# A change to a kernel

A Trainium2 kernel in raw Bass. Each change is traced through the code before it is run; then its result is given, and at the end why.

## The inputs

From the reference program:

~~~python
D_MODEL = 1024
BATCH = 1
SEQ = 512
DEPTH = 2
HEAD_DIM = 64
ATTN_Q_HEADS = D_MODEL // (2 * HEAD_DIM)
ATTN_KV_HEADS = max(1, ATTN_Q_HEADS // 4)
RET_HEADS = D_MODEL // (2 * HEAD_DIM)
ATTN_WIDTH = ATTN_Q_HEADS * HEAD_DIM
KV_WIDTH = ATTN_KV_HEADS * HEAD_DIM
RET_WIDTH = RET_HEADS * HEAD_DIM
MIX_WIDTH = ATTN_WIDTH + RET_WIDTH
IN_SPLITS = (ATTN_WIDTH,
             ATTN_WIDTH + KV_WIDTH,
             ATTN_WIDTH + 2 * KV_WIDTH,
             ATTN_WIDTH + 2 * KV_WIDTH + RET_WIDTH,
             ATTN_WIDTH + 2 * KV_WIDTH + 2 * RET_WIDTH,
             ATTN_WIDTH + 2 * KV_WIDTH + 3 * RET_WIDTH)
IN_WIDTH = ATTN_WIDTH + 2 * KV_WIDTH + 4 * RET_WIDTH
WINDOW = 128
ATTN_BLOCK = 128
RET_CHUNK = 128
ROPE_THETA = 10000.0
RET_THETA = 10000.0
D_FF = ((8 * D_MODEL // 3 + 127) // 128) * 128
LN_EPS = 1e-5
GN_EPS = 1e-6
DEEPNORM_ALPHA = (2 * DEPTH) ** 0.25
DEEPNORM_BETA = (8 * DEPTH) ** -0.25
DEPTH_2 = 1
N_META = 16
A_HEADS = 4
A_DK = 64
def setup_inputs(seed=0):
    out = dict(first_inputs(seed))
    for name, value in second_inputs(seed + 1).items():
        if name != "x":
            out[name + "_2"] = value
    return out
def setup_inputs(seed=0):
    import zlib
    import numpy as np
    out = dict(_drawn_inputs(seed))
    spreads = {}
    factors = {'attn_sinks': 8.0,
     'ffn1_norm_2': 4.47,
     'a_q_norm_2': 5.986,
     'a_k_norm_2': 6.563,
     'a_subln_2': 7.926,
     'b_kv_norm_2': 8.0,
     'b_q_norm_2': 8.0,
     'ffn2_norm_2': 8.0}
    for name, (base, spread) in spreads.items():
        noise = np.random.default_rng([zlib.crc32(name.encode()), seed]).standard_normal(out[name].shape)
        drawn = base * np.exp(spread * noise) if base else spread * noise
        out[name] = __import__('jax').numpy.asarray(drawn.astype(out[name].dtype))
    for name, factor in factors.items():
        out[name] = (out[name] * factor).astype(out[name].dtype)
    return out
~~~

## The kernel

This version passes the check below. Parts that the changes do not touch are left out, as marked.

~~~python
from contextlib import ExitStack
import numpy as np
import concourse.bass as bass
from concourse import mybir
F32 = mybir.dt.float32
F32R = mybir.dt.float32r
ALU = mybir.AluOpType
ACT = mybir.ActivationFunctionType
AX = mybir.AxisListType
P = 128
BIG = 1.0e30
SEQ = 512
META = 16
LEN = META + SEQ
TOK = slice(META, LEN)
MET = slice(0, META)
MID = META + SEQ // 2
HALF = LEN // 2
D = 1024
KT = D // P
# ... lines 21 to 23 left out
HD = 64
# ... lines 25 to 44 left out
GROUP = 3
# ... lines 46 to 98 left out
class Signal:
# ... lines 100 to 102 left out
    def at(self, key):
        return self.sem, self.value[key]
    def inc(self, key):
        assert self.keys[self.told] == key, (self.keys[self.told], key)
        self.told += 1
        return self.sem, self.by
# ... lines 109 to 111 left out
    def inc(self):
        self.count += 1
        return self.sem, 1
# ... lines 115 to 119 left out
    def wait_ge(self, sem, value):
        if self.seen.get(id(sem), 0) < value:
            self.seen[id(sem)] = value
            self.eng.wait_ge(sem, value)
def pieces(matrix, col_tile, tiles, first=0):
# ... lines 125 to 128 left out
    for turn, (key, n) in enumerate(uses):
        at = min(range(count + 1 - n), key=lambda a: (max(age[a:a + n]), a))
# ... lines 131 to 134 left out
def weight_plan():
    plan, first = [], {}
    def ffn(name, gate, up, down):
        first[name] = len(plan)
# ... lines 139 to 144 left out
        first[name] = len(plan)
# ... lines 146 to 167 left out
    slot, before, ring = [], [], []
# ... lines 169 to 177 left out
def pool_pieces(plan, first):
    names = list(first)
    mine = set(u for u, p in enumerate(plan) if p[0] in ("b2_in", "b2_out"))
    for name in names:
        if name.startswith("mix_"):
            mine |= set(range(first[name] + WIDE_GROUP + 1, first[name] + IN_TILES_1, 2))
    return mine
def build(nc, t):
    ctx = ExitStack()
    with ctx:
        sb = lambda name, shape, dt=F32: ctx.enter_context(nc.sbuf_tensor(name, shape, dt))
# ... lines 189 to 191 left out
        def signal(name, keys, by=1):
            keys = list(keys)
            if name not in sems:
                sems[name] = [ctx.enter_context(nc.semaphore(name)), 0]
            sem, base = sems[name]
            sems[name][1] += by * len(keys)
            return Signal(sem, base, keys, by)
# ... lines 199 to 201 left out
        x = sb("x", [P, KT, LEN])
        x_hi = sb("x_hi", [P, KT, LEN], F32R)
        x_lo = sb("x_lo", [P, KT, LEN], F32R)
        w_raw = [sb(f"w_raw{i}", [P, PIECE * P]) for i in range(RAW_SLOTS)]
        w_hi = [sb(f"w_hi{i}", [P, PIECE * P], F32R) for i in range(SPLIT_SLOTS)]
        w_lo = [sb(f"w_lo{i}", [P, PIECE * P], F32R) for i in range(SPLIT_SLOTS)]
        hid = [sb(f"hid{i}", [P, LEN]) for i in range(2)]
        z_sum = sb("z_sum", [P, LEN])
        neg_mean = sb("neg_mean", [P, LEN])
        sq_sum = sb("sq_sum", [P, LEN])
        square = [sb(f"square{i}", [P, LEN]) for i in range(2)]
        ident = sb("ident", [P, P])
        ones = sb("ones", [P, P])
        half = sb("half", [P, P])
        pairs = sb("pairs", [P, 2])
# ... lines 217 to 222 stand in the diff
            for i in range(WIDE_GROUP - GROUP):
                w_hi.append(peek.enter_context(
                    nc.sbuf_tensor(f"own_hi{i}", [P, PIECE * P], F32R)))
                w_lo.append(peek.enter_context(
                    nc.sbuf_tensor(f"own_lo{i}", [P, PIECE * P], F32R)))
        gain_at = t["gain_at"]
        halves = lambda tile: tile.rearrange("p (a n) -> p a n", a=2)
        two_halves = lambda b: psum[:, b:b + 2, 0:HALF]
        def gain(name, k=0, n=1):
            return gains[:, gain_at[name] + k:gain_at[name] + k + n]
# ... lines 233 to 256 left out
        left = [[] for _ in range(8)]
# ... lines 258 to 267 left out
        def dve_split(until):
            while turn["dve"] <= min(until, len(plan) - 1):
# ... lines 270 to 275 left out
                nc.vector.tensor_tensor(
                    w_lo[s][:, 0:n], w_raw[r][:, 0:n], w_hi[s][:, 0:n].bitcast(F32),
                    ALU.subtract).then_inc(*w_low_dve.inc(u))
        def pool_split(until):
            while turn["pool"] <= min(until, len(plan) - 1):
                u = turn["pool"]
                turn["pool"] += 1
                if u not in on_pool:
                    continue
                n, r, s = plan[u][3] * P, u % RAW_SLOTS, slot[u]
                pool.wait_ge(*w_high.at(u))
                nc.gpsimd.tensor_tensor(
                    w_lo[s][:, 0:n], w_raw[r][:, 0:n], w_hi[s][:, 0:n].bitcast(F32),
                    ALU.subtract).then_inc(*w_low_pool.inc(u))
# ... lines 290 to 300 left out
        def pe_wait_banks(held):
            for sem, value in held:
                pe.wait_ge(sem, value)
        def pe_piece(u, outs, operand, first, final, ks=None):
# ... lines 305 to 335 left out
        def outs_of(bank, wide, cut=None, part=None):
            if wide:
                both = [(psum[:, bank, 0:HALF], slice(0, HALF)),
# ... lines 339 to 347 left out
        def pe_group(u0, wide, banks, entry, tiles=GROUP):
            entry.pe_begin()
            late = range(GROUP, tiles)
            order = [(0, range(min(tiles, GROUP))), (1, range(min(tiles, GROUP))), (0, late),
                     (1, late)] + [(k, range(tiles)) for k in range(2, KT)]
            def pe_high(part, k, members):
                hi, lo, hi_made, lo_made = x_operand(entry, part)(k)
                for x_part, made in ((hi, hi_made), (lo, lo_made)):
                    for i in members:
# ... lines 357 to 359 left out
                        first = k == 0 and x_part is hi and (wide or part != 1)
# ... lines 361 to 376 left out
        def ffn(tag, u0, wide, entry, leave, group=GROUP, prepare=None):
# ... lines 378 to 409 left out
            def ffn_pe():
                for i in range(group):
                    pe_wait_banks(held(i))
                pe_group(u0, wide, [bank(i) for i in range(group)], entry, group)
                for i in range(group, n_up):
                    if prepare and i in (10, 14):
                        prepare.pe((i - 10) // 4)
                    if leave.first_mean and i == 20:
                        leave.pe_first_mean()
                    pe_wait_banks(held(i))
                    pe_piece(u0 + i, outs_of(bank(i), wide), x_operand(entry, None),
                             True, True).then_inc(*w_used.inc(u0 + i))
                if not wide:
                    for b in (4, 5):
                        left[b] = [reader([j for j in range(n_up) if bank(j) == b][-1])]
                for m in range(KT - 1):
                    pe_wait_banks(held(n_up + m))
# ... lines 427 to 432 left out
                pe_wait_banks(held(n_up + KT - 1))
# ... lines 434 to 438 left out
                pe_wait_banks([] if wide else left[last_bank[1]])
# ... lines 440 to 443 left out
                done.then_inc(*w_used.inc(u))
                pe_piece(u + 1, outs, hidden, False, False).then_inc(*w_used.inc(u + 1))
                pe_piece(u + 2, outs, hidden, False, True).then_inc(*w_used.inc(u + 2))
            def ffn_act():
                act_split(u0 + group)
                for s in range(n_up + 3 * KT - 2):
                    act_split(u0 + s + AHEAD)
                    if prepare and s == 15:
# ... lines 452 to 457 stand in the diff
                    if s < n_up and s % 2 and entry.late:
                        act.wait_ge(*rooted.at(f))
                        nc.scalar.activation(hid[f % 2][:, cols], hid[f % 2][:, cols],
                                             ACT.Silu).then_inc(*silu.inc(f))
                    elif s < n_up and s % 2:
                        act.wait_ge(*w_used.at(u0 + 2 * f))
                        if f >= 2:
                            act.wait_ge(*h_low.at(f - 2))
# ... lines 466 to 471 left out
                    if s > n_up:
                        leave.act_after(*divmod(s - n_up, 3))
            def ffn_dve():
                dve_split(u0 + group)
                for s in range(n_up + 3 * KT - 2):
                    f = s // 2
                    if s > n_up and (s - n_up) % 3 == 0:
                        leave.dve_before((s - n_up) // 3, bank)
# ... lines 480 to 485 stand in the diff
                        dve.wait_ge(*silu.at(f - 1))
                        dve.wait_ge(*w_used.at(u0 + 2 * f - 1))
                        h = view(hid[(f - 1) % 2][:, cols])
                        made = nc.vector.tensor_tensor(h, h, product(bank(2 * f - 1)), ALU.mult)
                        if entry.late:
                            made.then_inc(*dve_own.inc())
                            dve.wait_ge(*dve_own.done())
                            h = hid[(f - 1) % 2][:, cols]
                            made = nc.vector.tensor_tensor(h, h, z_sum[:, cols], ALU.mult)
                        made.then_inc(*gated.inc(f - 1))
                    if 3 <= s <= n_up + 1 and s % 2:
                        f = (s - 3) // 2
                        dve.wait_ge(*h_high.at(f))
                        nc.vector.tensor_tensor(
                            h_lo[:, f, cols], hid[f % 2][:, cols],
                            h_hi[:, f, cols].bitcast(F32),
                            ALU.subtract).then_inc(*h_low.inc(f))
                    if entry.late and s < n_up and s % 2:
                        f = s // 2
                        dve.wait_ge(*w_used.at(u0 + 2 * f))
                        dve.wait_ge(*entry.inverse.at(1))
                        if f >= 2:
                            dve.wait_ge(*h_low.at(f - 2))
                        nc.vector.tensor_tensor(
                            view(hid[f % 2][:, cols]), product(bank(2 * f)),
                            view(z_sum[:, cols]), ALU.mult).then_inc(*rooted.inc(f))
# ... lines 512 to 522 left out
            if leave.first_mean:
                leave.pool_pair()
            pool_split(u0 + n_up + 3 * KT - 1)
            sp_load(u0 + n_up + 3 * KT - 1)
            for m in range(KT - (3 if wide else 4), KT - 1):
                for b in range(width):
                    left[bank(n_up + m) + b] = [leave.z.at(m)]
            for part in (0, 1):
                left[last_bank[part]] = [leave.z.at((KT - 1, part))]
            own.close()
            leave.finish()
        class Norm:
            def __init__(self, tag, wide, u_next, ends=True, splits=True, in_parts=False):
                self.tag, self.wide, self.u_next = tag, wide, u_next
                self.cut = HALF if wide else MID
                self.parts = (0, 1)
                begin = 0 if wide else META
                self.cols = (slice(begin, self.cut), slice(self.cut, LEN))
                self.all = slice(begin, LEN)
                both = [(k, p) for p in (0, 1) for k in range(KT)]
                if in_parts:
                    self.z = signal("z", both)
                    self.sq = signal("sq", both)
                    self.sq_total = signal("sq_total", [key for key in both if 0 < key[0] < KT - 1])
                elif ends:
                    last = [(KT - 1, 0), (KT - 1, 1)]
                    self.half_down = signal("half_down", [0])
# ... lines 550 to 556 stand in the diff
                    self.scaled = signal("scaled", both)
                if splits:
                    self.high = signal("x_high", both)
# ... lines 560 to 566 stand in the diff
                if (part, k) == (0, 1):
                    self.pe_late(1)
            def hi(self, k, part):
                return self.high.at((k, part))
            def lo(self, k, part):
                return self.low.at((k, part))
            def pe_sum(self, at, tile, part, start, stop):
                return nc.tensor.matmul(
                    psum[:, 6 + part, at:at + self.n(part)], ones[:], tile[:, self.cols[part]],
                    start=start, stop=stop, skip_group_check=True)
# ... lines 577 to 581 left out
            def act_ready(self):
                nc.scalar.activation(lam[:, 7:8], eps[:, 1:2], ACT.Sqrt).then_inc(*act_own.inc())
            def act_square(self, k):
                act.wait_ge(*self.z.at(k))
                if k == 0:
                    out = sq_sum
                else:
                    out = square[k % 2]
                    if k >= 3:
                        act.wait_ge(*self.sq_total.at(k - 2))
                nc.scalar.activation(out[:, self.all], x[:, k, self.all],
                                     ACT.Square).then_inc(*self.sq.inc(k))
            def act_square_last(self, part):
# ... lines 595 to 597 left out
                nc.scalar.activation(square[1][:, c], x[:, KT - 1, c],
                                     ACT.Square).then_inc(*self.sq.inc((KT - 1, part)))
            def pool_square(self, k):
# ... lines 601 to 603 left out
                nc.gpsimd.tensor_tensor(
                    sq_sum[:, self.all], sq_sum[:, self.all], square[k % 2][:, self.all],
                    ALU.add).then_inc(*self.sq_total.inc(k))
# ... lines 607 to 609 left out
            def act_square_part(self, k, part):
# ... lines 611 to 614 left out
                nc.scalar.activation((square[k % 2] if k else sq_sum)[:, c], x[:, k, c],
                                     ACT.Square).then_inc(*self.sq.inc((k, part)))
            def pool_squares_part(self, part):
                c = self.cols[part]
                for k in range(1, KT - 1):
# ... lines 620 to 622 left out
                    nc.gpsimd.tensor_tensor(
                        sq_sum[:, c], sq_sum[:, c], square[k % 2][:, c],
                        ALU.add).then_inc(*self.sq_total.inc((k, part)))
            def dve_low(self, k, part, value, made):
                c = self.cols[part]
                dve.wait_ge(*self.high.at((k, part)))
                if made is not None:
                    dve.wait_ge(*made)
                nc.vector.tensor_tensor(x_lo[:, k, c], value, x_hi[:, k, c].bitcast(F32),
                                        ALU.subtract).then_inc(*self.low.inc((k, part)))
# ... lines 633 to 637 left out
        class LayerNorm(Norm):
            def __init__(self, tag, scale, g, b, eps_col, u_next, splits=True, in_parts=False):
                Norm.__init__(self, tag, False, u_next, True, splits, in_parts)
                self.scale, self.g, self.b, self.eps_col = scale, g, b, eps_col
                both = [(k, p) for p in (0, 1) for k in range(KT)]
# ... lines 643 to 652 left out
            def pool_pair(self):
                pool.wait_ge(*self.x_before(0))
                pool.wait_ge(*self.x_before(1))
                nc.gpsimd.tensor_tensor(neg_mean[:, TOK], x[:, 0, TOK], x[:, 1, TOK],
                                        ALU.add).then_inc(*self.paired.inc(0))
# ... lines 658 to 661 left out
            def act_negate(self, product):
                act.wait_ge(*self.mean_summed.at(0))
                nc.scalar.mul(neg_mean[:, TOK], product,
                              -self.scale / (2 * P)).then_inc(*self.negated.inc(0))
            def dve_shift(self, m):
# ... lines 667 to 670 left out
                nc.vector.scalar_tensor_tensor(
                    x[:, m, TOK], x[:, m, TOK], self.scale, neg_mean[:, TOK],
                    ALU.mult, ALU.add).then_inc(*self.shifted.inc(m))
            def act_mean2(self, part):
                c, n = self.cols[part], self.n(part)
                act.wait_ge(*self.summed.at(part))
                nc.scalar.activation(neg_mean[:, c], psum[:, 6 + part, 0:n], ACT.Square,
                                     scale=1.0 / D).then_inc(*self.mean2.inc(part))
            def act_root(self, part):
                c = self.cols[part]
                act.wait_ge(*self.variance.at(part))
                nc.scalar.activation(
                    z_sum[:, c], z_sum[:, c], ACT.Sqrt,
                    bias=eps[:, self.eps_col:self.eps_col + 1]).then_inc(*self.root.inc(part))
            def act_out(self, k, part):
                c = self.cols[part]
                act.wait_ge(*self.scaled.at((k, part)))
                nc.scalar.activation(x_hi[:, k, c], x[:, k, c], ACT.Identity,
                                     bias=gain(self.b, k)).then_inc(*self.high.inc((k, part)))
                nc.scalar.activation(x[:, k, c], x[:, k, c], ACT.Identity,
                                     bias=gain(self.b, k)).then_inc(*self.moved.inc((k, part)))
# ... lines 692 to 709 left out
            def dve_variance(self, part):
                c, n = self.cols[part], self.n(part)
                dve.wait_ge(*self.mean2.at(part))
                nc.vector.scalar_tensor_tensor(
                    z_sum[:, c], psum[:, 6 + part, 256:256 + n], 1.0 / D, neg_mean[:, c],
                    ALU.mult, ALU.subtract).then_inc(*self.variance.inc(part))
            def dve_inverse(self, part):
                c = self.cols[part]
                dve.wait_ge(*self.root.at(part))
                nc.vector.reciprocal(z_sum[:, c], z_sum[:, c]).then_inc(*self.inverse.inc(part))
            def dve_centre(self, k, part):
                c, n = self.cols[part], self.n(part)
                dve.wait_ge(*self.inverse.at(part))
                nc.vector.scalar_tensor_tensor(
                    x[:, k, c], psum[:, 6 + part, 0:n], -1.0 / D, x[:, k, c],
                    ALU.mult, ALU.add).then_inc(*self.centred.inc((k, part)))
            def dve_scale(self, k, part):
                c = self.cols[part]
                dve.wait_ge(*self.centred.at((k, part)))
# ... lines 729 to 733 left out
            def dve_z_last(self, part):
                c = self.cols[part]
                dve.wait_ge(*self.last_done(part))
                nc.vector.tensor_tensor(x[:, KT - 1, c], x[:, KT - 1, c],
                                        self.last_product(part),
                                        ALU.add).then_inc(*self.z.inc((KT - 1, part)))
# ... lines 740 to 760 left out
            def finish_pool(self):
                self.pool_sums()
                pool_split(self.u_next + 3)
            def pe_late(self, part):
# ... lines 765 to 767 left out
                self.pe_sum(256, square[1], part, False,
                            True).then_inc(*self.summed.inc(part))
# ... lines 770 to 772 left out
        class FfnNorm(LayerNorm):
            first_mean = True
# ... lines 775 to 778 left out
            def pe_first_mean(self):
                pe_wait_banks(left[6])
                self.pe_mean(psum[:, 6, :])
                left[6] = [self.negated.at(0)]
            def act_first_mean(self):
                self.act_negate(psum[:, 6, :])
            def pe_after(self, m, p):
                pass
            def pe_last(self, part, at):
                if (part, at) == (1, 1):
                    pe.wait_ge(*self.total.at(KT - 2))
                    for p in (0, 1):
                        pe_wait_banks(left[6 + p])
# ... lines 792 to 800 left out
            def dve_before(self, m, bank):
# ... lines 802 to 804 left out
                nc.vector.tensor_tensor(
                    x[:, k, TOK], x[:, k, TOK], psum[:, bank(self.n_up + k), :],
                    ALU.add).then_inc(*self.z.inc(k))
            def dve_after(self, m, p):
                pass
            def pool_sums(self):
                for k in range(1, KT - 1):
                    pool.wait_ge(*self.z.at(k))
                    if k > 1:
                        pool.wait_ge(*self.total.at(k - 1))
                    nc.gpsimd.tensor_tensor(
                        z_sum[:, TOK], (x[:, 0] if k == 1 else z_sum)[:, TOK], x[:, k, TOK],
                        ALU.add).then_inc(*self.total.inc(k))
                    self.pool_square(k)
        class RmsNorm(Norm):
# ... lines 820 to 832 left out
            def pe_sums(self):
                pe.wait_ge(*self.sq_total.at(KT - 2))
                for p in (0, 1):
                    pe_wait_banks(left[6 + p])
# ... lines 837 to 842 left out
            def pe_late(self, part):
                pe.wait_ge(*self.sq.at((KT - 1, part)))
                self.pe_sum(0, square[1], part, False, True).then_inc(*self.summed.inc(part))
# ... lines 846 to 848 left out
            def dve_z(self, m, product, done):
# ... lines 850 to 852 left out
                nc.vector.scalar_tensor_tensor(view, product, self.scale, view, ALU.mult,
                                               ALU.add).then_inc(*self.z.inc(m))
# ... lines 855 to 859 left out
            def dve_z_last(self, part):
# ... lines 861 to 863 left out
                nc.vector.scalar_tensor_tensor(
                    x[:, KT - 1, c], self.last_product(part), self.scale, x[:, KT - 1, c],
                    ALU.mult, ALU.add).then_inc(*self.z.inc((KT - 1, part)))
            def act_root(self, part):
                act.wait_ge(*self.summed.at(part))
                nc.scalar.activation(
                    z_sum[:, self.cols[part]], psum[:, 6 + part, 0:self.n(part)], ACT.Sqrt,
                    bias=eps[:, 1:2], scale=1.0 / D).then_inc(*self.root.inc(part))
            def act_out(self, k, part):
                c = self.cols[part]
                act.wait_ge(*self.scaled.at((k, part)))
                nc.scalar.copy(x_hi[:, k, c], self.y[k % 4][:, c]).then_inc(
# ... lines 876 to 890 left out
            def dve_inverse(self, part):
                c = self.cols[part]
                dve.wait_ge(*self.root.at(part))
                nc.vector.reciprocal(z_sum[:, c], z_sum[:, c]).then_inc(*self.inverse.inc(part))
            def dve_scale(self, k, part):
                c = self.cols[part]
                dve.wait_ge(*self.inverse.at(part))
                nc.vector.scalar_tensor_tensor(
                    self.y[k % 4][:, c], x[:, k, c], gain(self.g, k), z_sum[:, c],
# ... lines 900 to 902 left out
            def finish_dve(self):
                order = [(k, p) for p in (0, 1) for k in range(KT)]
                self.dve_z_last(0)
                self.dve_inverse(0)
                for i, (k, part) in enumerate(order):
                    if (k, part) == (1, 0):
                        self.dve_z_last(1)
                    if (k, part) == (5, 0):
                        self.dve_inverse(1)
# ... lines 912 to 915 left out
            def finish_pool(self):
                self.pool_squares()
                pool_split(self.u_next + 3)
            def leave_banks(self):
                for part in (0, 1):
                    left[6 + part] = [self.root.at(part)]
        class LateRoot(RmsNorm):
            late = True
            def act_out(self, k, part):
                c = self.cols[part]
                act.wait_ge(*self.z.at((k, part)))
                act.wait_ge(*self.z.at((KT - 1, part)))
                nc.scalar.mul(x_hi[:, k, c], x[:, k, c], gain(self.g, k)).then_inc(
                    *self.high.inc((k, part)))
            def dve_lowered(self, k, part):
                c = self.cols[part]
                dve.wait_ge(*self.high.at((k, part)))
                nc.vector.scalar_tensor_tensor(
# ... lines 934 to 982 stand in the diff
                    if k == 4:
                        self.act_mean2(1)
                    self.act_out(k, 0)
                    if k == 4:
                        self.act_root(1)
# ... lines 988 to 1017 stand in the diff
        class Output(RmsNorm):
            def __init__(self, x_done):
                RmsNorm.__init__(self, "out", False, None, None, x_done, 0.5)
                self.stored = signal("stored", range(KT + 1), by=16)
            def pe_last(self, part, at):
                pass
            def act_after(self, m, p):
                pass
            def finish(self):
# ... lines 1027 to 1032 left out
                for part in (0, 1):
                    m, c = KT - 1, self.cols[part]
                    sp.wait_ge(*self.z.at((m, part)))
                    nc.sync.dma_start(t["out"][m * P:(m + 1) * P, c.start - META:c.stop - META],
                                      x[:, m, c]).then_inc(*self.stored.inc(m + part))
                sp.wait_ge(*self.stored.at(KT))
        class MixNorm(LayerNorm):
            def __init__(self, tag, g, b, u_next, u_out, x_done):
                LayerNorm.__init__(self, tag, ALPHA, g, b, 0, u_next, True, True)
                self.x_before, self.u_out, self.u_second = x_done, u_out, u_out + OUT_PAIRS
                both = [(k, p) for p in (0, 1) for k in range(KT)]
                self.z_first = signal("z_first", range(KT))
                self.left_sum = signal("left_sum", [key for key in both if 0 < key[0] < KT - 1])
            def dve_first(self, m, product):
                dve.wait_ge(*out_done.at((self.u_out + m // 2, m % 2)))
                dve.wait_ge(*self.shifted.at(m))
                nc.vector.tensor_tensor(x[:, m, TOK], x[:, m, TOK], product,
                                        ALU.add).then_inc(*self.z_first.inc(m))
            def product(self, m, part):
                return psum[:, self.bank(part * KT + m), 0:self.n(part)]
            def dve_second(self, m, part):
# ... lines 1054 to 1056 left out
                nc.vector.tensor_tensor(x[:, m, c], x[:, m, c], self.product(m, part),
                                        ALU.add).then_inc(*self.z.inc((m, part)))
                if 0 < m < KT - 1:
# ... lines 1060 to 1062 left out
                    nc.vector.tensor_tensor(
                        hid[0][:, c], (x[:, 0] if m == 1 else hid[0])[:, c], x[:, m, c],
                        ALU.add).then_inc(*self.left_sum.inc((m, part)))
            def pe_sums(self, part):
                pe.wait_ge(*self.left_sum.at((KT - 2, part)))
                pe_wait_banks(self.stat_banks[part])
# ... lines 1069 to 1072 left out
            def pe_within(self, part, k):
                if (part, k) == (0, 2):
                    self.pe_sums(1)
# ... lines 1076 to 1151 left out
        def mixer_1(layer, entry, leave):
# ... lines 1153 to 1155 left out
            tensor = lambda name, shape, dt=F32: own.enter_context(
                nc.sbuf_tensor(f"{name}_{layer}", shape, dt))
# ... lines 1158 to 1242 left out
            summed = signal("denom_sum", keys("denom"))
# ... lines 1244 to 1279 left out
            def pe_wait_side(step, item):
                at, before = banks[step, item]
                for bank, held in before:
                    if held is None:
                        pe_wait_banks(left[bank])
# ... lines 1285 to 1315 left out
            def mixer_pe():
                for i in range(WIDE_GROUP):
                    pe_wait_banks(left[i])
# ... lines 1319 to 1446 left out
            def mixer_act():
                for step, item in order:
# ... lines 1449 to 1477 left out
                    elif step == "exp":
# ... lines 1479 to 1481 left out
                        for a in range(4):
                            nc.scalar.activation(s[:, a, 0:width], s[:, a, 0:width], ACT.Exp,
                                                 bias=st[:, a:a + 1],
# ... lines 1485 to 1508 left out
                    elif step == "o_square":
# ... lines 1510 to 1512 left out
                        nc.scalar.activation(o_sq[:], o[item % 2], ACT.Square).then_inc(
                            *o_squared.inc(item))
                    elif step == "o_root":
                        act.wait_ge(*o_stat.at(item))
                        nc.scalar.activation(o_sq[:], psum[:, banks["r_stat", item][0], :],
                                             ACT.Sqrt, bias=eps[:, 1:2],
                                             scale=1.0 / HD).then_inc(*o_root.inc(item))
# ... lines 1520 to 1528 left out
                    elif step == "r_high":
                        act.wait_ge(*r_gated.at(item))
                        act.wait_ge(*w_used.at(u0 + IN_TILES_1 - 1))
                        nc.scalar.copy(x_hi[:, 4 + item, TOK], y_r[:, item, :]).then_inc(
# ... lines 1533 to 1535 left out
            def mixer_dve():
                dve.wait_ge(*tab_loaded.at(0))
                for step, item in order:
# ... lines 1539 to 1549 left out
                    elif step == "turned":
# ... lines 1551 to 1553 left out
                        nc.vector.tensor_tensor(out, out, swap[item % 4], ALU.add).then_inc(
                            *turned.inc(item))
                    elif step == "mask":
# ... lines 1557 to 1563 left out
                        nc.vector.scalar_tensor_tensor(
                            s, psum[:, b:b + 2, :].rearrange(
                                "p b (j k) -> p (b j) k", j=2)[:, :, 0:width], HD ** -0.5,
                            table("band")[:, 2 * P - width:].unsqueeze(1).to_broadcast(
                                [P, 4, width]), ALU.mult, ALU.add).then_inc(*masked.inc(item))
# ... lines 1569 to 1703 left out
            second = IN_TILES_1 + KT
# ... lines 1705 to 1780 left out
        class Mix2Norm(LateRoot):
# ... lines 1782 to 1805 left out
            def pe_within(self, part, k):
                if (part, k) == (1, 4):
                    self.pe_sums(1)
# ... lines 1809 to 1857 left out
        def mixer_2(entry, leave):
# ... lines 1859 to 1861 left out
            tensor = lambda name, shape, dt=F32: own.enter_context(
                nc.sbuf_tensor("b2_" + name, shape, dt))
# ... lines 1864 to 2278 left out
            def mixer_act():
                for step, item in order:
# ... lines 2281 to 2386 left out
                    elif step == "relu":
# ... lines 2388 to 2393 left out
                        for s in range(2):
                            last = nc.scalar.activation(
                                pos[s][:, 0:n], two_views(at, s, n), ACT.Relu,
                                scale=HD ** -0.5)
# ... lines 2398 to 2413 left out
                    elif step == "a_out":
# ... lines 2415 to 2418 left out
                        nc.scalar.activation(a_s[item % 2][1][:, 0:P], out, ACT.Square,
                                             scale=st[:, 4:5],
                                             accum_out=o_root[h][:, b:b + 1]).then_inc(
                                                 *tell(step, item))
                    elif step == "o_root":
                        act.wait_ge(*made("a_out", 4 * item + NB - 1))
                        nc.scalar.activation(o_root[item], o_root[item], ACT.Sqrt,
                                             bias=eps[:, 1:2], scale=1.0 / P).then_inc(
# ... lines 2427 to 2457 left out
            def mixer_dve():
                dve.wait_ge(*edge_loaded.at(0))
                for step, item in order:
# ... lines 2461 to 2470 left out
                    elif step == "k_norm":
                        root = buffer("k_square", item)
# ... lines 2473 to 2478 left out
                    elif step == "c_norm":
                        root = buffer("c_square", 0)
# ... lines 2481 to 2665 left out
            second = IN_TILES_2 + KT
# ... lines 2667 to 2685 left out
        meta_loaded = signal("meta_loaded", [0], by=16)
# ... lines 2687 to 2689 left out
        ones_set = signal("ones_set", [0])
# ... lines 2691 to 2693 left out
        class Start:
            parts, cut, late = (0,), None, False
            def pe_begin(self):
                pass
            def pe_within(self, part, k):
                pass
# ... lines 2700 to 2830 left out
    at, cols, n = {}, [], 0
    for name, v in parts.items():
        at[name] = (n, n + v.shape[1])
# ... lines 2834 to 2891 left out
    gain_at, cols = {}, []
# ... lines 2893 to 2928 left out
~~~

## The check

Each version is built for the chip and then run in the instruction-level simulator with its race detector on. The run must end, and the outputs must be finite and agree with the reference within bounds. A version can fail by a data race, a semaphore race, a deadlock, NaN or inf, wrong values, a read of memory that it has not written, or a refusal by the build. The simulator fills memory that was never written with NaN and refuses most reads of bytes that still belong to an earlier tile.

## Change 1, to the kernel above

~~~diff
--- before.py
+++ after.py
@@ -217,6 +217,7 @@
         eps = sb("eps", [P, 8])
         gains = sb("gains", [P, t["gains"].shape[1]])
         lam = sb("lam", [P, 8])
+        shift2 = sb("shift2", [P, KT])
         psum = ctx.enter_context(nc.psum_tensor("psum", [P, 8, 512], F32))
         with ExitStack() as peek:
             peek.enter_context(nc.sbuf_tensor("before_own", [P, PIECE * LEN], F32))
@@ -452,6 +453,8 @@
                         prepare.act()
                     if prepare and s == 30:
                         prepare.act_stored()
+                    if leave.before_block and s == 12:
+                        leave.act_meta()
                     if leave.first_mean and s == 22:
                         leave.act_first_mean()
                     f = s // 2
@@ -480,6 +483,8 @@
                     dve_split(u0 + s + AHEAD)
                     if prepare and s in (11, 16):
                         prepare.dve((s - 11) // 5)
+                    if leave.before_block and s == 15:
+                        leave.dve_meta()
                     if leave.first_mean and 24 <= s < 24 + 2 * KT and s % 2 == 0:
                         leave.dve_shift((s - 24) // 2)
                     if 2 <= s <= n_up and s % 2 == 0:
@@ -550,7 +555,8 @@
                     self.z = signal("z", [*range(KT - 1), *last])
                     self.sq = signal("sq", [*range(KT - 1), *last])
                     self.sq_total = signal("sq_total", range(1, KT - 1))
-                self.summed = signal("summed", (0, 1))
+                if ends:
+                    self.summed = signal("summed", (0, 1))
                 self.root = signal("root", (0, 1))
                 self.inverse = signal("inverse", (0, 1))
                 if not self.late:
@@ -560,7 +566,7 @@
                     self.low = signal("x_low", both)
             def n(self, part):
                 return self.cols[part].stop - self.cols[part].start
-            late, first_mean = False, False
+            late, first_mean, before_block = False, False, False
             def pe_begin(self):
                 pass
             def pe_within(self, part, k):
@@ -934,49 +940,126 @@
                     x_lo[:, k, c], x[:, k, c], gain(self.g, k), x_hi[:, k, c].bitcast(F32),
                     ALU.mult, ALU.subtract).then_inc(*self.low.inc((k, part)))
         class SecondNorm(LateRoot):
-            def pe_within(self, part, k):
-                if (part, k) == (0, 1):
+            squares = [sq_sum, square[0], square[1]]
+            def pe_begin(self):
+                pe.wait_ge(*self.first.meta_low.at(KT - 1))
+            def pe_square(self, k, part):
+                if k == 0:
+                    pe.wait_ge(*self.first.mean_copied.at(part))
+                pe.wait_ge(*self.first.sq2.at((k, part)))
+                done = self.first.pe_sum(256, self.squares[k % 3], part, k == 0, k == KT - 1)
+                done.then_inc(*self.first.sq2_summed.inc((k, part)))
+            def pe_within(self, part, step):
+                if (part, step) == (0, 1):
                     self.first.pe_late(1)
-                if (part, k) == (1, 9):
-                    self.first.pe_rms(0)
-                if (part, k) == (2, 0):
-                    self.first.pe_rms(1)
+                k = step if step < 2 else step - 2
+                if part < 2 and step not in (2, 3):
+                    if k:
+                        self.pe_square(k - 1, part)
+                    elif part:
+                        self.pe_square(KT - 1, 0)
+                if (part, step) == (2, 0):
+                    self.pe_square(KT - 1, 1)
+            def n(self, part):
+                return self.first.n(part)
+            def act_root(self, part):
+                c = self.first.cols[part]
+                act.wait_ge(*self.first.sq2_summed.at((KT - 1, part)))
+                nc.scalar.activation(
+                    z_sum[:, c], psum[:, 6 + part, 256:256 + self.n(part)], ACT.Sqrt,
+                    bias=eps[:, 1:2], scale=1.0 / D).then_inc(*self.root.inc(part))
+            def dve_inverse(self, part):
+                c = slice(0, MID) if part == 0 else slice(MID, LEN)
+                dve.wait_ge(*self.root.at(part))
+                if part == 0:
+                    dve.wait_ge(*self.first.meta_root.at(0))
+                nc.vector.reciprocal(z_sum[:, c], z_sum[:, c]).then_inc(*self.inverse.inc(part))
         class BlockNorm(FfnNorm):
+            before_block = True
             def __init__(self, tag, g, b, g2, u_next, x_done):
                 FfnNorm.__init__(self, tag, g, b, u_next, x_done, False)
                 both = [(k, p) for p in (0, 1) for k in range(KT)]
                 self.second = SecondNorm(tag + "_rms", True, g2, u_next, ends=False)
                 self.second.first = self
+                self.mean_copied = signal("mean_copied", (0, 1))
                 self.sq2 = signal("sq2", both)
-                self.total2 = signal("total2", [key for key in both if key[0]])
-            def spread(self, part):
-                return slice(0, MID) if part == 0 else slice(MID, LEN)
+                self.sq2_summed = signal("sq2_summed", both)
+                self.shift2 = signal("shift2", [0])
+                self.meta_squared = signal("meta_squared", [0])
+                self.meta_summed = signal("meta_summed", [0])
+                self.meta_root = signal("meta_root", [0])
+                self.meta_high = signal("meta_high", range(KT))
+                self.meta_low = signal("meta_low", range(KT))
+            def act_meta(self):
+                act.wait_ge(*meta_loaded.at(0))
+                nc.scalar.activation(
+                    square[0][:, 0:KT * META].rearrange("p (k n) -> p k n", k=KT), x[:, :, MET],
+                    ACT.Square).then_inc(*self.meta_squared.inc(0))
+                for k in range(KT):
+                    nc.scalar.mul(x_hi[:, k, MET], x[:, k, MET], gain(self.second.g, k)).then_inc(
+                        *self.meta_high.inc(k))
+            def pe_first_mean(self):
+                FfnNorm.pe_first_mean(self)
+                pe.wait_ge(*self.meta_squared.at(0))
+                pe_wait_banks(left[7])
+                for k in range(KT):
+                    done = nc.tensor.matmul(
+                        psum[:, 7, 0:META], ones[:], square[0][:, k * META:(k + 1) * META],
+                        start=k == 0, stop=k == KT - 1)
+                done.then_inc(*self.meta_summed.inc(0))
+                left[7] = [self.meta_root.at(0)]
+            def act_first_mean(self):
+                FfnNorm.act_first_mean(self)
+                act.wait_ge(*self.meta_summed.at(0))
+                nc.scalar.activation(z_sum[:, MET], psum[:, 7, 0:META], ACT.Sqrt, bias=eps[:, 1:2],
+                                     scale=1.0 / D).then_inc(*self.meta_root.inc(0))
+            def dve_meta(self):
+                for k in range(KT):
+                    dve.wait_ge(*self.meta_high.at(k))
+                    nc.vector.scalar_tensor_tensor(
+                        x_lo[:, k, MET], x[:, k, MET], gain(self.second.g, k),
+                        x_hi[:, k, MET].bitcast(F32), ALU.mult, ALU.subtract).then_inc(
+                            *self.meta_low.inc(k))
+                nc.vector.tensor_tensor(shift2[:], gain(self.b, 0, KT), gain(self.second.g, 0, KT),
+                                        ALU.mult).then_inc(*self.shift2.inc(0))
+            def act_root(self, part):
+                c, n = self.cols[part], self.n(part)
+                FfnNorm.act_root(self, part)
+                nc.scalar.mul(neg_mean[:, c], psum[:, 6 + part, 0:n],
+                              -1.0 / D).then_inc(*self.mean_copied.inc(part))
+            def dve_centre(self, k, part):
+                c = self.cols[part]
+                dve.wait_ge(*self.inverse.at(part))
+                dve.wait_ge(*self.mean_copied.at(part))
+                nc.vector.tensor_tensor(x[:, k, c], x[:, k, c], neg_mean[:, c],
+                                        ALU.add).then_inc(*self.centred.inc((k, part)))
             def act_out(self, k, part):
-                c, full = self.cols[part], self.spread(part)
+                c, second = self.cols[part], self.second
                 act.wait_ge(*self.scaled.at((k, part)))
+                nc.scalar.activation(x_hi[:, k, c], x[:, k, c], ACT.Identity,
+                                     bias=shift2[:, k:k + 1], scale=gain(second.g, k)).then_inc(
+                                         *second.high.inc((k, part)))
                 nc.scalar.activation(x[:, k, c], x[:, k, c], ACT.Identity,
                                      bias=gain(self.b, k)).then_inc(*self.moved.inc((k, part)))
+                if k >= 3:
+                    act.wait_ge(*self.sq2_summed.at((k - 3, part)))
                 act.wait_ge(*self.moved.at((k, part)))
-                nc.scalar.mul(x_hi[:, k, full], x[:, k, full], gain(self.second.g, k)).then_inc(
-                    *self.second.high.inc((k, part)))
-                if k >= 3:
-                    act.wait_ge(*self.total2.at((k - 2, part)))
-                nc.scalar.activation((square[k % 2] if k else sq_sum)[:, full], x[:, k, full],
+                nc.scalar.activation(second.squares[k % 3][:, c], x[:, k, c],
                                      ACT.Square).then_inc(*self.sq2.inc((k, part)))
             def dve_lowered(self, k, part):
-                full, second = self.spread(part), self.second
+                c, second = self.cols[part], self.second
                 dve.wait_ge(*second.high.at((k, part)))
+                dve.wait_ge(*self.moved.at((k, part)))
                 nc.vector.scalar_tensor_tensor(
-                    x_lo[:, k, full], x[:, k, full], gain(second.g, k),
-                    x_hi[:, k, full].bitcast(F32), ALU.mult, ALU.subtract).then_inc(
-                        *second.low.inc((k, part)))
+                    x_lo[:, k, c], x[:, k, c], gain(second.g, k), x_hi[:, k, c].bitcast(F32),
+                    ALU.mult, ALU.subtract).then_inc(*second.low.inc((k, part)))
             def finish_act(self):
                 self.act_ready()
                 self.act_square_last(0)
                 self.act_mean2(0)
                 self.act_root(0)
                 act_split(self.u_next + 2)
-                act.wait_ge(*meta_loaded.at(0))
+                act.wait_ge(*self.shift2.at(0))
                 for k in range(KT):
                     if k == 2:
                         self.act_square_last(1)
@@ -988,30 +1071,13 @@
                 act_split(self.u_next + 3)
                 for k in range(KT):
                     self.act_out(k, 1)
-                self.second.act_root(0)
+                    if k == 4:
+                        self.second.act_root(0)
                 self.second.act_root(1)
             def finish_dve(self):
                 LayerNorm.finish_dve(self)
                 self.second.dve_inverse(0)
                 self.second.dve_inverse(1)
-            def finish_pool(self):
-                self.pool_sums()
-                pool_split(self.u_next + 2)
-                for part in (0, 1):
-                    full = self.spread(part)
-                    for k in range(1, KT):
-                        pool.wait_ge(*self.sq2.at((k, part)))
-                        if k > 1:
-                            pool.wait_ge(*self.total2.at((k - 1, part)))
-                        nc.gpsimd.tensor_tensor(
-                            sq_sum[:, full], sq_sum[:, full], square[k % 2][:, full],
-                            ALU.add).then_inc(*self.total2.inc((k, part)))
-                pool_split(self.u_next + 3)
-            def pe_rms(self, part):
-                pe.wait_ge(*self.centred.at((KT - 1, part)))
-                pe.wait_ge(*self.total2.at((KT - 1, part)))
-                self.second.pe_sum(0, sq_sum, part, True, True).then_inc(
-                    *self.second.summed.inc(part))
             def leave_banks(self):
                 for part in (0, 1):
                     left[6 + part] = [self.second.root.at(part)]
~~~

### Trace

1. Hunks in order.
 - `shift2` [P, 8] F32 is added to SBUF.
 - `ffn_act` calls `act_meta` at s == 12; `ffn_dve` calls `dve_meta` at s == 15.
 - `summed` is created only with `ends`; a `before_block` flag is added.
 - `SecondNorm`: new `pe_begin`, per-k `pe_square` into banks 6 and 7 from column 256, and its own `n`, `act_root` and `dve_inverse`.
 - `BlockNorm`: new semaphores; meta columns handled in the FFN through `square[0]`, bank 7 and `z_sum[:, MET]`; the mean copied to `neg_mean`; `x_hi` made before the bias; three rotating square buffers.
 - The Pool totals and `pe_rms` are removed.

2. Can the meta squares clash with other users of `square[0]`? `act_meta` writes columns 0..127 and tells `meta_squared`. PE waits on it at i == 20, issues eight matmuls of 16 columns into bank 7, and tells `meta_summed`. The next ACT writer is `act_square(2)` at s > 44 (n_up is 44 from D_FF = 2816). ACT has waited on `meta_summed` at s == 22. The earlier norm's Pool reads fed its PE sums, whose `summed` ACT waited on. Whether `prepare` uses `square` is in left-out lines.

3. Who wrote `x[:, :, MET]`? `act.wait_ge(*meta_loaded.at(0))` stands before both ACT reads. DVE waits `meta_high.at(k)` per k, so the load is ordered for it too. PE waits `meta_low.at(KT - 1)` in `pe_begin`; DVE completed that after every `meta_high`, so `x_hi` and `x_lo` meta columns are ready.

4. Bank 7 in the FFN: `pe_wait_banks(left[7])`, start at k = 0, stop at k = 7, then ACT reads after `meta_summed`. `left[7] = [self.meta_root.at(0)]` is what the later `pe_wait_banks(left[6 + p])` takes. The bank function is left out, but bank 6 is already borrowed in the same place and `left[4]`, `left[5]` are the up-tile ends. ACT writes `z_sum[:, 0:16]`, while `pool_sums` touches only TOK. No overlap.

5. Meta-phase waits: ACT at s == 12 needs only the load. DVE at s == 15 needs ACT at 12. PE at i == 20 needs ACT at 12. ACT at 22 needs PE at 20, and it already needed the mean from there. No return edge is seen.

6. Could the new sum's `start` wipe a live sum? The Trainium skill's PSUM page says `first_mm` clears bits for the whole bank, not data. For part 0, bank 6 holds the mean sum at 0:256 and the square sum at 256:512. `pe_square(0, 0)` waits `mean_copied(0)`. ACT increments that after reading 0:256, and before that waited `variance(0)`, which follows the DVE read of 256:512. Both sums are closed. `dve_centre` now reads `neg_mean`, so no DVE read of the bank remains beside the PE writes. Part 1 is the same in bank 7, after `pe_late(1)`. Widths: META..MID is 256 and MID..LEN is 256, so 256 + 256 ends at 512.

7. `neg_mean` is rewritten by ACT after `variance(part)`, which was its reader; `dve_centre` waits `mean_copied`. Ordered both ways.

8. Order of `sq2_summed`: keys run (0..7, 0), then (0..7, 1). Trips: (0,0) does nothing; (0,1) does `pe_late(1)` and square (0,0); steps 2 and 3 do nothing; (0,4) gives (1,0); (0,9) gives (6,0); (1,0) gives (7,0); (1,1) gives (0,1); (1,9) gives (6,1); (2,0) gives (7,1). This is sixteen in key order, so the `inc` assertion holds.

9. Rotation: k % 3 gives `sq_sum`, `square[0]`, `square[1]`. k = 3 waits `sq2_summed(0)`, and k = 7 waits `sq2_summed(4)`. Do the first three touch bytes of the old sums? Part 0 of all three was consumed before `summed(0)`, waited in `act_mean2(0)`. `act_square_last(1)` writes `square[1]` part-1 columns, disjoint from `act_out(2, 0)`. Part-1 writes follow `act_mean2(1)`. Closed.

10. Is there a cycle between ACT and PE? `act_out(3, 0)` needs PE (0,1), which needs `sq(7,1)` (ACT at k == 2), `sq2(0,0)` and the high and low pieces of steps 0 and 1. `act_out(4, 0)` needs PE step 4, beyond steps 2 and 3. Those run `late = range(GROUP, tiles)`. With more than three tiles they would need `w_high(u0 + 3)`, which ACT issues only after all of part 0: a deadlock. The consumer is wide, however: two banks a tile, with 6 and 7 kept for statistics, leaves three tiles, and `ffn` defaults to `group=GROUP`. Its call site is left out. With three tiles, late is empty and `act_split(self.u_next + 2)` suffices.

11. DVE in that chain: variance(1) waits ACT after `act_out(3, 0)`, which now needs low(0,0) and low(1,0) on PE. centre(0,1) needs ACT past `act_out(4, 0)`, so low up to about 2. `LayerNorm.finish_dve` is left out, so its lag cannot be checked. Only a long lag of the lowered steps, or an early wait for part 1, would close a cycle. The last needed one, `act_out(7, 0)`, waits only for square 4, so slack exists.

12. Part 1: `second.act_root(0)` after k == 4 waits square (7,0), issued at PE (1,0). It overwrites `z_sum` columns 16..271, whose last reader is scale (7,0), already waited as `scaled`. `second.act_root(1)` follows `scaled(7,1)`. `dve_inverse(0)` covers 0..271 after `root(0)` and `meta_root`; part 1 covers 272..527. No gap is left.

13. Values: `x_hi` is g2·x + b·g2, with `shift2` waited in `finish_act`; x then becomes x + b. ACT reads x for `x_hi` before the in-place write. `dve_lowered` waits `high` and `moved` and gives g2·(x + b) minus `x_hi`. The consumer cuts at 264 while part 0 writes through 271, so part 0 is covered. The root uses the sum over D in both ranges.

14. `summed` without increments would shift later bases; the new condition removes its keys for the second norm, and nothing of it reads `summed` now. `root` and `inverse` keep first-then-second order. Removing the Pool loop leaves no wait on `total2`. `finish_pool` falls back to sums and a split. All new operands are legal: GpSimd has none, and ACT and DVE write SBUF F32 or F32R. SBUF growth is 32 bytes before padding.

15. Weighing: no certain fault was met. The riskiest new access is the restart of banks 6 and 7 at column 256, closed by `pe.wait_ge(*self.first.mean_copied.at(part))`. The remaining doubt is a deadlock through the unseen DVE order or a larger group. The forecast is a pass.

Verdict before the run: it passes the check (chance of passing: 77 in 100).

### Result

The version passed the check. It also gave the right result on a Trainium2 chip.

## Why change 1 passed

A near version failed with a data race:

~~~text
PsumBankConflict: PSUM bank conflict (core 0): PE WRITE(psum) and the earlier DVE READ(psum) both use PSUM bank 6, partitions 0-31, and nothing orders them: the earlier instruction is DVE instruction #1197 and engine PE is only synchronized with DVE instructions through #1196.
[cut]
~~~

From that version to this one:

~~~diff
--- before.py
+++ after.py
@@ -556,5 +556,6 @@
                     self.sq = signal("sq", [*range(KT - 1), *last])
                     self.sq_total = signal("sq_total", range(1, KT - 1))
-                self.summed = signal("summed", (0, 1))
+                if ends:
+                    self.summed = signal("summed", (0, 1))
                 self.root = signal("root", (0, 1))
                 self.inverse = signal("inverse", (0, 1))
@@ -945,7 +946,7 @@
             def pe_square(self, k, part):
                 if k == 0:
-                    pe.wait_ge(*self.first.variance.at(part))
+                    pe.wait_ge(*self.first.mean_copied.at(part))
                 pe.wait_ge(*self.first.sq2.at((k, part)))
-                done = self.first.pe_sum(256, self.squares[k % 3], part, False, k == KT - 1)
+                done = self.first.pe_sum(256, self.squares[k % 3], part, k == 0, k == KT - 1)
                 done.then_inc(*self.first.sq2_summed.inc((k, part)))
             def pe_within(self, part, step):
@@ -981,4 +982,5 @@
                 self.second = SecondNorm(tag + "_rms", True, g2, u_next, ends=False)
                 self.second.first = self
+                self.mean_copied = signal("mean_copied", (0, 1))
                 self.sq2 = signal("sq2", both)
                 self.sq2_summed = signal("sq2_summed", both)
@@ -1021,4 +1023,15 @@
                 nc.vector.tensor_tensor(shift2[:], gain(self.b, 0, KT), gain(self.second.g, 0, KT),
                                         ALU.mult).then_inc(*self.shift2.inc(0))
+            def act_root(self, part):
+                c, n = self.cols[part], self.n(part)
+                FfnNorm.act_root(self, part)
+                nc.scalar.mul(neg_mean[:, c], psum[:, 6 + part, 0:n],
+                              -1.0 / D).then_inc(*self.mean_copied.inc(part))
+            def dve_centre(self, k, part):
+                c = self.cols[part]
+                dve.wait_ge(*self.inverse.at(part))
+                dve.wait_ge(*self.mean_copied.at(part))
+                nc.vector.tensor_tensor(x[:, k, c], x[:, k, c], neg_mean[:, c],
+                                        ALU.add).then_inc(*self.centred.inc((k, part)))
             def act_out(self, k, part):
                 c, second = self.cols[part], self.second
~~~

The easiest place to break was PSUM banks 6 and 7. There `pe_square` writes the new sums from column 256 while the first norm is still finishing its tiles.

In the near version `pe_square` waited only on `self.first.variance.at(part)` and on the square. The inherited `dve_centre` reads `psum[:, 6 + part, 0:n]` once for each k, long after `variance`. The wait on `sq2.at((0, 0))` orders PE only behind scale (0, 0) and what DVE issued before it; how many centres that covers stands in left-out lines. The message names a DVE read of bank 6, #1197, with PE synchronized only through #1196. That read is likely the next centre.

In this version ACT copies the scaled mean to `neg_mean` after the wait on `variance`. The new `dve_centre` reads `neg_mean`, so DVE has no later read of the bank. `pe.wait_ge(*self.first.mean_copied.at(part))` orders PE behind the last ACT read, and through ACT behind the DVE variance read.

The rule comes from the message and from the Trainium skill's PSUM page: two engines must be ordered by bank and quadrant, disjoint columns included.

The near version also passed `False` as `start`. The closed sum's bits would still be set, so the new squares would be added onto the old total. That effect was not run; `k == 0` prevents it.

The trace in hindsight. The forecast was right. Step 6 decided it: it found that DVE no longer reads the bank and that `mean_copied` follows both earlier readers. Step 7 closed the new use of `neg_mean`. Step 10 inferred the group of three tiles, and step 11 left the order of `LayerNorm.finish_dve` open; both rest on left-out lines. The pass settles that neither closes a deadlock here. Steps 2 and 4 also left `prepare` and the bank function unseen, and no race was reported there. Step 6 did not ask what `start` left false would do; the printed `k == 0` covers it.

To carry over. When a new matmul sum reuses a PSUM bank, list every remaining read or write of that bank by another engine, per loop trip and at any column. Check that PE's wait follows the last of them, and that, where no other sum in that bank is still open, the first matmul of the new sum sets `start`.
